# A change to a kernel

A Trainium2 kernel in raw Bass. Each change is traced through the code before it is run; then its result is given, and at the end why.

## The inputs

From the reference program:

~~~python
D_MODEL = 1024
BATCH = 1
SEQ = 128
DEPTH = 2
DEC_BATCH = 1
DEC_SEQ = 128
PAST_LEN = 128
GRID_W = 64
ROPE_THETA = 10000.0
NORM_EPS = 1e-6
Q_BLOCK = 128
RET_HEADS = 4
RET_QK_DIM = 64
RET_V_DIM = 64
RET_CHUNK = 128
DIFF_HEADS = 4
DIFF_QK_DIM = 32
DIFF_V_DIM = 2 * DIFF_QK_DIM
MLA_HEADS = 8
MLA_Q_LORA = 256
MLA_KV_LORA = 128
MLA_NOPE_DIM = 64
MLA_ROPE_DIM = 32
MLA_V_DIM = 64
RET_QK_W = RET_HEADS * RET_QK_DIM
RET_V_W = RET_HEADS * RET_V_DIM
DIFF_QK_W = DIFF_HEADS * 2 * DIFF_QK_DIM
DIFF_V_W = DIFF_HEADS * DIFF_V_DIM
MLA_V_W = MLA_HEADS * MLA_V_DIM
MIX_W = RET_V_W + DIFF_V_W + MLA_V_W
IN_SPLITS = (RET_QK_W, RET_QK_W, RET_V_W, RET_V_W, DIFF_QK_W, DIFF_QK_W, DIFF_V_W, MLA_Q_LORA, MLA_KV_LORA, MLA_ROPE_DIM)
IN_W = sum(IN_SPLITS)
N_EXPERTS = 64
TOP_K = 6
N_GROUPS = 8
TOPK_GROUPS = 4
EXPERT_FF = 256
SHARED_FF = 256
ROUTED_SCALE = 2.5
EXPERT_BLOCK = 128
kernel_name = 'hybrid_ret_diff_mla_moe_dit_step'
~~~

The reference program's inputs, by name, type and shape:

~~~text
x_prompt: float32 [1, 128, 1024]
x_sample: float32 [1, 128, 1024]
cache_diff_k: float32 [1, 2, 4, 128, 64]
cache_diff_v: float32 [1, 2, 4, 128, 64]
cache_mla_ckv: float32 [1, 2, 128, 128]
cache_mla_kpe: float32 [1, 2, 128, 32]
state_ret_fwd: float32 [1, 2, 4, 64, 64]
state_ret_bwd: float32 [1, 2, 4, 64, 64]
c: float32 [1, 1024]
c_ctx: float32 [1024]
w_ada: float32 [2, 1024, 6144]
b_ada: float32 [2, 6144]
norm_mix: float32 [2, 1024]
norm_ffn: float32 [2, 1024]
norm_final: float32 [1024]
w_in: float32 [2, 1024, 2208]
ret_decay_fwd: float32 [2, 4]
ret_decay_bwd: float32 [2, 4]
diff_lambda: float32 [2, 4, 32]
diff_subln: float32 [2, 64]
mla_q_norm: float32 [2, 256]
mla_w_uq: float32 [2, 256, 768]
mla_kv_norm: float32 [2, 128]
mla_w_ukv: float32 [2, 128, 1024]
w_out: float32 [2, 1024, 1024]
router_w: float32 [2, 1024, 64]
router_bias: float32 [2, 64]
exp_w_gate: float32 [2, 64, 1024, 256]
exp_w_up: float32 [2, 64, 1024, 256]
exp_w_down: float32 [2, 64, 256, 1024]
sh_w_gate: float32 [2, 1024, 256]
sh_w_up: float32 [2, 1024, 256]
sh_w_down: float32 [2, 256, 1024]
~~~

## The kernel

This version passes the check below. Parts that the changes do not touch are left out, as marked.

~~~python
import math
from contextlib import ExitStack
import numpy as np
import concourse.bass as bass
from concourse import mybir
F32 = mybir.dt.float32
BF16 = mybir.dt.bfloat16
I32 = mybir.dt.int32
U32 = mybir.dt.uint32
ALU = mybir.AluOpType
ACT = mybir.ActivationFunctionType
AX = mybir.AxisListType
P = 128
D = 1024
NC_ = D // P
G = 2
T = G * P
DEPTH = 2
# ... lines 19 to 21 left out
RET_H, RET_D = 4, 64
DIF_H, DIF_D, DIF_V = 4, 32, 64
MLA_H, MLA_N, MLA_R, MLA_V = 8, 64, 32, 64
MLA_QK = MLA_N + MLA_R
Q_LORA, KV_LORA = 256, 128
# ... lines 27 to 44 left out
CONSTS = ["ident", "ones", "rot_d", "rot_m", "cos_d", "sin_d", "cos_m", "sin_m", "fwd", "bwd", "before", "iota", "cols",
          "order"]
CO = {n: P * i for i, n in enumerate(CONSTS)}
COL = {"i+1": 0, "C-i": 1, "C-1-i": 2, "i": 3, "eps": 4, "sel": 5, "first": 13, "cap": 16}
FIRST_W = len(CONSTS) * P + G * NC_ + DEPTH * 6 * NC_ + 4 * NC_
LATE_W = 4 * 512 + DEPTH * (64 + 64 + KV_LORA + Q_LORA + 128 + 8)
# ... lines 51 to 99 left out
def stream_items():
# ... lines 101 to 103 left out
    for l in range(DEPTH):
# ... lines 105 to 123 left out
def trunk(nc, t, out):
    ctx = ExitStack()
    with ctx:
# ... lines 127 to 132 left out
        dn = sb("dn", [P, RING, 2, D])
        cst = sb("cst", [P, FIRST_W])
# ... lines 135 to 138 left out
        cond = cst[:, at:at + G * NC_].rearrange("p (g c) -> p g c", g=G)
        at += G * NC_
        b_ada = cst[:, at:at + DEPTH * 6 * NC_].rearrange("p (l s c) -> p l s c", l=DEPTH, s=6)
        at += DEPTH * 6 * NC_
        gains = cst[:, at:at + 4 * NC_].rearrange("p (a c) -> p a c", a=4)
        late = sb("late", [P, LATE_W])
        ckT = late[:, 0:512].rearrange("p (l c t) -> p l c t", l=DEPTH, c=2)
        cv = late[:, 512:1024].rearrange("p (l h e) -> p l h e", l=DEPTH, h=DIF_H)
        clT = late[:, 1024:1280].rearrange("p (l t) -> p l t", l=DEPTH)
        crT = late[0:MLA_QK, 1280:1536].rearrange("p (l t) -> p l t", l=DEPTH)
        s0 = late[:, 1536:2048].rearrange("p (l m d e) -> p l m d e", l=DEPTH, m=2, d=2)
        rows = late[:, 2048:LATE_W].rearrange("p (l n) -> p l n", l=DEPTH)
        condw = sb("condw", [P, NC_, 32])
        mod = sb("mod", [P, DEPTH, 6, NC_, G])
# ... lines 153 to 155 left out
        dec = sb("dec", [P, DEPTH, 8])
        decv = sb("decv", [P, 4, 4])
        nlam = sb("nlam", [P, DEPTH])
        small = sb("small", [P, 512])
        arena = sb("arena", [P, ARENA])
        flag_i = sb("flag_i", [1, DEPTH], I32)
        order_i = sb("order_i", [1, DEPTH, E], I32)
# ... lines 163 to 167 left out
        def split(ap, *sizes):
            o, parts = 0, []
            for n in sizes:
                parts.append(ap[:, o:o + n])
                o += n
            return parts
        kmT = carve(MLA_H * 3 * P).rearrange("p (h k t) -> p h k t", h=MLA_H, k=3)
        qmT = carve(MLA_H * T).rearrange("p (h t) -> p h t", h=MLA_H)
        vm = carve(3 * 512).rearrange("p (k n) -> p k n", k=3)
# ... lines 177 to 184 left out
        ckvT = carve(3 * P).rearrange("p (k t) -> p k t", k=3)
# ... lines 186 to 196 left out
        a_q, a_k, a_s = split(dn[:, 1].rearrange("p j n -> p (j n)"), 2 * T, 2 * T, 8 * P)
# ... lines 198 to 200 left out
        a_v, a_x, a_kd, a_dm = split(dn[:, 2].rearrange("p j n -> p (j n)"), G * 256, 4 * P, 2 * 256, 4 * P)
# ... lines 202 to 208 left out
        h_tok = carve(G * D).rearrange("p (g c t) -> p g c t", g=G, c=NC_)
        final_gain = carve(D)
# ... lines 211 to 215 left out
        yy = carve(D).rearrange("p (c t) -> p c t", c=NC_)
# ... lines 217 to 244 left out
        fifth_dn = carve(2 * D).rearrange("p (j n) -> p j n", j=2)
        fourth_dn = carve(2 * D).rearrange("p (j n) -> p j n", j=2)
        PS = ctx.enter_context(nc.psum_tensor("PS", [P, 8, 512], F32))
        def C(name, w=P, parts=P):
            return cst[0:parts, CO[name]:CO[name] + w]
        def col(name, w=1):
            o = CO["cols"] + COL[name]
            return cst[:, o:o + w]
        ident = C("ident")
# ... lines 254 to 266 left out
            u = ap.unsqueeze(axis)
            s = list(u.shape)
            s[axis] = n
            return u.to_broadcast(s)
        names = """const_in x_in small_in gain_in router_in router_done weights_used store_done
            gate_done up_done down_done sh_down order_ready sh_dn_in fixed_dn_in last_fixed_in
            quad_gate_in quad_up_in quad_dn_in pair_gate_in pair_up_in pair_dn_in
            cond_ready caches_placed
            ada_r ada_sel ada_mod
            sq_ready sq_summed ss_ready std_ready rstd_ready rstd_spread xn_ready h_a h_d amp_ready
            proj qk_ready rv_ready dq_ready dk_ready cq_raw latent_std cqn_ready ckvn_ready
            decay_args decay_exps
            t_latents cqT_ready ckvT_ready
            ret_s sT_ready ret_x cross_ready t_k ktok_ready d_rot d_roped uq qm_ready
            ret_o ret_sum ret_std ret_mixed kv_p kv_ready kpe_rot kpe_roped q_rot q_roped
            ukv_k km_a km_rows ukv_v vm_ready
            s_half s_ready nb_ready exp_done p_scaled dt_turned dt_out pt_turned pt_even pt_odd pv_done o_done dif_sum dif_std dif_normed
            t_mix mixT_a mixT_d wo_done x_bank
# ... lines 285 to 291 stand in the diff
               "w sel pe xg silu hid out y".split()} for l in range(DEPTH)]
        items = stream_items()
        number = {it: n for n, it in enumerate(items)}
        ends = [number[("shared", l, 0)] + 1 for l in range(DEPTH)]
        starts = [0] + ends[:-1]
        item_slot, expert_slot = {}, []
        for l in range(DEPTH):
            off = 0 if l == 0 else expert_slot[l - 1][1]
            for n in range(starts[l], ends[l]):
                item_slot[n] = (off + n - starts[l]) % RING
            expert_slot.append([(off + ends[l] - starts[l] + j) % RING for j in range(RING)])
        loaded_at, cum, fixed_at = {}, [0] * RING, []
        for l in range(DEPTH):
            for n in range(starts[l], ends[l]):
                cum[item_slot[n]] += 32 if items[n][0] in ("shared", "mla") else 16
                loaded_at[items[n]] = cum[item_slot[n]]
            for j in range(RING - 1):
                cum[expert_slot[l][j]] += 32
# ... lines 310 to 315 left out
                                                                      third * THIRD:(third + 1) * THIRD]
        items_ada = [("ada", n // 12, n % 12) for n in range(12 * DEPTH)]
        ada_flushed = (0, 4, 16)
        stores_in_layer = 6
        def ada_here(step, l, *places):
            for at in places:
                for n in ADA_AT[l].get(at, []):
                    step(n)
        PIECE_AT = {2: 1, 3: 2, 0: 3, 1: 4}
        def projected(eng, l, k, part):
            if part == 0:
                eng.wait_ge(S["proj"], 4 * l + PIECE_AT[k])
            else:
                eng.wait_ge(S["weights_used"], number[("w_in", l, k)] + 1)
        STEPS = (((0, 1), (2, 3), (4, 5), (6,), (7,)), ((0, 1), (2, 3), (4, 5), (6, 7)))
        def steps_of(k):
            return STEPS[(k + 1) % 2]
        def x_steps(k):
# ... lines 334 to 339 stand in the diff
        NEG_MAX, SUM, MAX, INV_SUM = range(4)
        def maps_of(i):
            return 8 if i % 3 == 0 else 4
        def unit_bank(i):
            return 2 * (i % 2)
        def unit_scale(i):
            return (DIF_D if i < 3 else MLA_QK) ** -0.5
        def map_at(i, j):
            w = 8 * P // maps_of(i)
            return PS[:, unit_bank(i) + j % 2, j // 2 * w:j // 2 * w + w]
        def unit_small(i, what):
            o = 340 + 16 * what + 8 * (i % 2)
            return small[:, o:o + maps_of(i)]
        def chain(eng, own):
            count = [0]
            def link(ins):
                count[0] += 1
                ins.then_inc(own, 1)
# ... lines 358 to 371 left out
        def over_loads(sp, l):
            o = ov[l]
            with sp.If(over_flag(sp, l) > 0):
                sp.wait_ge(S["up_done"], ROUNDS * (l + 1) - 1)
                sp.wait_ge(S["down_done"], ROUNDS * (l + 1) - 1)
                with sp.Fori(0, E) as e:
                    sp.wait_ge(o["pe"], e * (PE_STEPS * OW) + BEFORE)
                    x = expert_in(sp, l, bass.ds(e, 1))
                    for half, name in enumerate(("gate", "up")):
                        sp.dma_start(gu[:, expert_slot[l][1], half * NC_ * FF:(half + 1) * NC_ * FF],
# ... lines 382 to 389 left out
        def _(sp):
            def gate_or_up(l, x, half):
                return t[f"exp_w_{('gate', 'up')[half]}"][l, bass.ds(x, 1)].rearrange("e (p c) n -> (e p) (c n)", c=NC_)
            def down(l, x):
                return t["exp_w_down"][l, bass.ds(x, 1)].rearrange("e (p j) n -> (e p) (j n)", j=2)
            def gu_block(j, l, half):
                if j == RING:
                    return (fifth_gate, fifth_up)[half]
                if j == RING - 1 and half == 1:
                    return fourth_up
                return gu[:, expert_slot[l][j], half * NC_ * FF:(half + 1) * NC_ * FF]
            def dn_block(j):
                return (dn[:, j] if j < RING - 1 else (fourth_dn, fifth_dn)[j - RING + 1]).rearrange("p j n -> p (j n)")
            def load_fixed(j, l):
                slot = expert_slot[l][j]
                for half in range(2):
                    sp.dma_start(gu_block(j, l, half), gate_or_up(l, j, half)).then_inc(gu_loaded[slot], 16)
# ... lines 407 to 421 left out
            sp.dma_start(cst[:, :], t["packed_first"]).then_inc(S["const_in"], 16)
            for l in range(DEPTH):
                for n in range(starts[l], ends[l]):
# ... lines 425 to 454 left out
                    else:
                        for half, name in enumerate(("gate", "up")):
                            sp.dma_start(gu[:, slot, half * NC_ * FF:(half + 1) * NC_ * FF],
# ... lines 458 to 474 left out
                for half in range(2):
                    sp.dma_start(gu_block(RING, l, half), gate_or_up(l, FIXED - 1, half)).then_inc(S["last_fixed_in"], 16)
# ... lines 477 to 526 left out
        def _(pool):
# ... lines 528 to 533 left out
            for l in range(DEPTH):
# ... lines 535 to 539 left out
                pool.tensor_copy(ckvT[:, 1, :], clT[:, l])
                pool.tensor_copy(kpeT[0:MLA_QK, 1, :], crT[:, l]).then_inc(S["caches_placed"], 1)
        @block.scalar
        def _(act):
            link, settle = chain(act, S["act_own"])
# ... lines 545 to 549 left out
            def ada(n):
# ... lines 551 to 555 left out
                A(rada[:, :], PS[:, 7, :], ACT.Copy).then_inc(S["ada_r"], 1)
                settle("ada_r")
            def norm(k):
                if k % 2:
                    A(small[:, 500:501], col("eps"), ACT.Sqrt)
                for b, cs in enumerate(steps_of(k)):
# ... lines 562 to 565 left out
                    A(hT[:, cs[0]:cs[-1] + 1, :], xT[:, cs[0]:cs[-1] + 1, :], ACT.Square).then_inc(S["sq_ready"], len(cs))
                act.wait_ge(S["ss_ready"], k + 1)
                sums = (small[:, 0:G], PS[:, 5, 0:2 * G:2]) if k % 2 else (small[:, 0:T], PS[:, 5, 0:T])
                A(*sums, ACT.Sqrt, bias=col("eps"), scale=1.0 / D).then_inc(S["std_ready"], 1)
# ... lines 570 to 576 left out
                for c in range(NC_):
                    act.wait_ge(S["xn_ready"], NC_ * k + c + 1)
                    A(hT[:, c, 0:P], xn[:, c, 0:P], ACT.Identity, scale=amp[:, w, c, 0:1],
                      bias=mod[:, l, 3 * w, c, 0:1]).then_inc(S["h_a"], 1)
            for l in range(DEPTH):
                U0 = UNITS * l
                def exps(i):
                    act.wait_ge(S["nb_ready"], U0 + i + 1)
                    w = 8 * P // maps_of(i)
                    for j in range(maps_of(i)):
                        ins = A(prob[:, i % 2, j * w:j * w + w], map_at(i, j), ACT.Exp,
                                bias=unit_small(i, NEG_MAX)[:, j:j + 1], scale=unit_scale(i),
                                accum_out=unit_small(i, SUM)[:, j:j + 1])
                    ins.then_inc(S["exp_done"], 1)
                def turned_maps(i):
                    act.wait_ge(S["dt_turned"], 3 * l + i + 1)
                    A(probT[:, i % 2, 0:4], PS[:, unit_bank(i), :].rearrange("p (t q) -> p t q", t=4),
                      ACT.Copy).then_inc(S["dt_out"], 1)
                def odd_half(i):
                    act.wait_ge(S["pt_turned"], 2 * (3 * l + i - 2))
                    A(probT[:, i % 2, 4:8], PS[:, unit_bank(i) + 1, :].rearrange("p (t q) -> p t q", t=4),
                      ACT.Copy).then_inc(S["pt_odd"], 1)
                def store(dst, src):
                    act.dma_start(dst, src).then_inc(S["store_done"], 16)
                    stores.append(dst)
                stores = []
                norm(2 * l)
                projected(act, l, 2, 0)
                A(dqT, PS[:, 4, :].rearrange("p (c t) -> p c t", c=2), ACT.Copy).then_inc(S["dq_ready"], 1)
                act.wait_ge(S["small_in"], 16)
                A(small[:, 260:268], r_dec(l), ACT.Exp)
                act.wait_ge(S["decay_args"], 2 * l + 1)
                A(small[:, 300:302], small[:, 298:300], ACT.Exp).then_inc(S["decay_exps"], 1)
                def values_and_latent(g):
                    projected(act, l, 3, g)
                    link(A(squares, PS[:, 4 + g, 256:512], ACT.Square, accum_out=small[:, 304 + g:305 + g]))
                    A(dv_tok[:, g], PS[:, 4 + g, 0:256], ACT.Copy)
                    A(cqn[:, g], PS[:, 4 + g, 256:512], ACT.Copy).then_inc(S["cq_raw"], 1)
                values_and_latent(0)
                exps(0)
# ... lines 617 to 622 stand in the diff
                    link(A(squares[:, 0:128], PS[:, 4, 256 * g:256 * g + 128], ACT.Square,
                           accum_out=small[:, 310 + g:311 + g]))
                A(small[:, 306:308], small[:, 304:306], ACT.Sqrt, bias=col("eps"), scale=1.0 / Q_LORA)
                A(small[:, 312:314], small[:, 310:312], ACT.Sqrt, bias=col("eps"),
                  scale=1.0 / KV_LORA).then_inc(S["latent_std"], 1)
                A(small[:, 501:502], col("eps"), ACT.Exp)
                turned_maps(1)
# ... lines 630 to 640 stand in the diff
                      ACT.Copy).then_inc(S["qm_ready"], 1)
                queries(0)
                queries(1)
                turned_maps(2)
                ada_here(ada, l, "UQ")
                queries(2)
                queries(3)
                act.wait_ge(S["decay_args"], 2 * l + 2)
                A(decv[:, :, :], decv[:, :, :], ACT.Exp)
                A(dmat, dmat, ACT.Exp).then_inc(S["decay_exps"], 1)
                ada_here(ada, l, "UK")
                for h in range(MLA_H):
                    if h % 2 == 0:
                        act.wait_ge(S["ukv_k"], 4 * l + h // 2 + 1)
                    at = 64 * (h % 2)
                    A(kmT[0:64, h], PS[at:at + 64, k_bank(h // 2), 0:3 * P].rearrange("p (k t) -> p k t", k=3),
                      ACT.Copy).then_inc(S["km_a"], 1)
                for k in range(3):
                    if k < 2:
# ... lines 660 to 666 stand in the diff
                act.wait_ge(S["cq_raw"], 2 * l + 2)
                store(out["diff_v"][0, l].rearrange("h t d -> t h d"),
                      dv_tok[:, 0].rearrange("p (h d) -> p h d", h=DIF_H))
                act.wait_ge(S["ckvn_ready"], l + 1)
                store(out["mla_ckv"][0, l], ckvn[:, 0])
                store(out["mla_kpe"][0, l], kpe[:, 0, MLA_N:])
                projected(act, l, 0, 0)
                A(qT, PS[:, 5, :].rearrange("p (c t) -> p c t", c=2), ACT.Copy).then_inc(S["qk_ready"], 1)
                odd_half(3)
                ada_here(ada, l, "P0a")
                projected(act, l, 0, 1)
                A(kT, PS[:, 4, :].rearrange("p (c t) -> p c t", c=2), ACT.Copy,
                  scale=RET_D ** -0.5).then_inc(S["qk_ready"], 1)
                odd_half(4)
                ada_here(ada, l, "P0b")
                exps(5)
                act.wait_ge(S["dif_sum"], l + 1)
                A(small[:, 478:486], small[:, 470:478], ACT.Sqrt, bias=col("eps"),
                  scale=1.0 / DIF_V).then_inc(S["dif_std"], 1)
                def value_and_gate(g):
                    projected(act, l, 1, g)
                    A(v_tok[:, g], PS[:, 5 - g, 0:256], ACT.Copy)
# ... lines 689 to 695 left out
                A(mixT[:, 2:4, :], PS[:, 3, :].rearrange("p (k t) -> p k t", k=2), ACT.Copy).then_inc(S["mixT_a"], 1)
                act.wait_ge(S["ret_sum"], l + 1)
                A(small[:, 328:336], small[:, 320:328], ACT.Sqrt, bias=col("eps"),
                  scale=1.0 / RET_D).then_inc(S["ret_std"], 1)
                act.wait_ge(S["kv_p"], l + 1)
                A(kv_out[0:64], PS[0:64, 4, :].rearrange("p (d h e) -> p d h e", d=2, h=4),
                  ACT.Copy).then_inc(S["kv_ready"], 1)
# ... lines 703 to 711 left out
                if l == DEPTH - 1:
                    act.dma_start(final_gain, t["norm_final"].partition_broadcast(P)).then_inc(S["gain_in"], 16)
                for g in range(G):
                    act.wait_ge(S["t_h"], 2 * l + g + 1)
                    A(h_tok[:, g], PS[:, 2 * g:2 * g + 2, :].rearrange("p b (c t) -> p (b c) t", c=4), ACT.Copy
                      ).then_inc(S["h_tok_a"], 1)
                def results(n):
                    half = slice(64 * n, 64 * n + 64)
                    return A(yy[:, :, half], PS[:, 7 - n, :].rearrange("p (t c) -> p c t", c=NC_), ACT.Copy)
                act.wait_ge(S["counted"], l + 1)
                A(turned_in, PS[0:E, 7, :].rearrange("p (a t) -> p a t", a=4), ACT.Copy).then_inc(S["turned_masks"], 1)
# ... lines 723 to 726 left out
                A(xg[:, 0:4], PS[:, 4, :].rearrange("p (c t) -> p c t", c=4), ACT.Copy).then_inc(S["xg_a"], 1)
                def hidden_and_results(m, u, last=False):
                    act.wait_ge(S["up_done"], m * 2 + (r0 + u + 1))
                    A(sact, PS[:, 5, 0:FF], ACT.Silu).then_inc(S["silu_ready"], 1)
                    if not last:
                        act.wait_ge(S["gathered"], m * 4 + (2 * (g0 + u + 1) + 1))
                        A(xg[:, 0:4], PS[:, 4, :].rearrange("p (c t) -> p c t", c=4), ACT.Copy).then_inc(S["xg_a"], 1)
                    for n in range(2):
                        act.wait_ge(S["down_a" if n == 0 else "down_done"], m * 2 + (r0 + u + 1))
                        results(n).then_inc(S["y_out"], 1)
# ... lines 737 to 739 left out
                    for u in (2, 3):
                        hidden_and_results(m, u)
                hidden_and_results(TURNS - 1, 2)
                o = ov[l]
                with act.If(over_flag(act, l) > 0):
                    with act.Fori(0, E) as e:
                        for w in range(OW):
                            act.wait_ge(o["pe"], e * (PE_STEPS * OW) + (PE_STEPS * w + GATHERED))
                            A(over_xg[:, 0:4], PS[:, 4, :].rearrange("p (c t) -> p c t", c=4), ACT.Copy
                              ).then_inc(o["xg"], 1)
                            act.wait_ge(o["pe"], e * (PE_STEPS * OW) + (PE_STEPS * w + UPPED))
                            A(sact, PS[:, 5, 0:FF], ACT.Silu).then_inc(o["silu"], 1)
                            for n in range(2):
                                act.wait_ge(o["pe"], e * (PE_STEPS * OW) + (PE_STEPS * w + DOWNED + n))
                                results(n).then_inc(o["y"], 1)
                hidden_and_results(TURNS - 1, 3, last=True)
            for b in range(4):
# ... lines 757 to 765 stand in the diff
                act.dma_start(out[name][0], y_tok[:, g]).then_inc(S["store_done"], 16)
            act.wait_ge(S["store_done"], 16 * (stores_in_layer * DEPTH + 2))
        @block.vector
        def _(v):
            link, settle = chain(v, S["dve_own"])
            tt, ts, stt = v.tensor_tensor, v.tensor_scalar, v.scalar_tensor_tensor
            v.wait_ge(S["x_in"], 16)
            v.wait_ge(S["const_in"], 16)
            def ada(third):
                la, q = divmod(third, 3)
                v.wait_ge(S["ada_sel"], third + 1)
                tt(mod[:, la, 2 * q:2 * q + 2], PS[:, 6, 0:32].rearrange("p (s c g) -> p s c g", s=2, g=G),
                   bc(b_ada[:, la, 2 * q:2 * q + 2], 3, G), ALU.add).then_inc(S["ada_mod"], 1)
                settle("ada_mod")
            def ada_lag(l, *places):
                for at in places:
                    for n in ADA_AT[l].get(at, []):
                        if n % 4 == 0 and n not in ada_flushed:
                            ada(n // 4 - 1)
            def amplify(k):
                l, w = divmod(k, 2)
                v.wait_ge(S["ada_mod"], (1, 4, 4, 6)[k])
# ... lines 788 to 792 left out
            def norm(k):
                v.wait_ge(S["std_ready"], k + 1)
                l, w = divmod(k, 2)
                if k % 2:
                    v.reciprocal(small[:, G:2 * G], small[:, 0:G]).then_inc(S["rstd_ready"], 1)
                    v.wait_ge(S["rstd_spread"], l + 1)
                    factors = PS[:, 5, T:2 * T]
                else:
                    link(v.reciprocal(small[:, 0:T], small[:, 0:T]))
                    factors = small[:, 0:T]
# ... lines 803 to 821 left out
            for l in range(DEPTH):
# ... lines 823 to 865 left out
                def results(i):
                    n = maps_of(i)
                    v.wait_ge(S["pv_done"], U0 + i + 1)
                    heads, at = (od[:, 0], 470) if i == 0 else (od[:, 1, 128 * (i - 1):128 * i], 472 + 2 * i)
                    tt(heads.rearrange("p (h e) -> p h e", e=DIF_V),
                       PS[:, unit_bank(i), 0:32 * n].rearrange("p (h e) -> p h e", e=DIF_V),
                       bc(unit_small(i, INV_SUM)[:, 0:n:2], 2, DIF_V), ALU.mult).then_inc(S["o_done"], 1)
                    settle("o_done")
                    link(tt(osq[:, 0:32 * n], heads, heads, ALU.mult))
                    ins = v.tensor_reduce(small[:, at:at + n // 2], osq[:, 0:32 * n].rearrange("p (h e) -> p h e", e=DIF_V),
                                          AX.X, ALU.add)
                    if i == 2:
                        ins.then_inc(S["dif_sum"], 1)
                        settle("dif_sum")
                    else:
                        link(ins)
# ... lines 882 to 891 left out
                prod = small[:, 404:468].rearrange("p (a d) -> p a d", a=2)
                link(tt(prod, lam_r[:, :, 0], lam_r[:, :, 1], ALU.mult))
                v.tensor_reduce(small[:, 298:300], prod, AX.X, ALU.add).then_inc(S["decay_args"], 1)
# ... lines 895 to 900 left out
                link(tt(nlam[:, l:l + 1], small[:, 301:302], small[:, 300:301], ALU.subtract))
# ... lines 902 to 917 left out
                v.reciprocal(small[:, 314:316], small[:, 306:308])
                link(v.reciprocal(small[:, 316:318], small[:, 312:314]))
                for g in range(G):
                    ins = stt(cqn[:, g], cqn[:, g], small[:, 314 + g:315 + g], r_qn(l), ALU.mult, ALU.mult)
                ins.then_inc(S["cqn_ready"], 1)
                for g in range(G):
                    stt(ckvn[:, g], PS[:, 4, 256 * g:256 * g + 128], small[:, 316 + g:317 + g], r_kvn(l), ALU.mult, ALU.mult)
# ... lines 925 to 927 left out
                results(0)
                ada_lag(l, "P4")
                negated_max(2)
                results(1)
                combined(2)
                link(ts(dec[:, l], small[:, 260:268], -1.0, None, ALU.mult))
                for k, (c, o) in enumerate((("i+1", 0), ("C-i", 4), ("C-1-i", 0), ("i", 4))):
                    link(ts(decv[:, k], dec[:, l, o:o + 4], col(c), None, ALU.mult))
                for h in range(RET_H):
                    dst = dmat[:, h % 2, h // 2]
                    link(ts(dst, C("fwd"), dec[:, l, h:h + 1], None, ALU.mult))
                    ins = stt(dst, C("bwd"), dec[:, l, 4 + h:5 + h], dst, ALU.mult, ALU.add)
                    if h < RET_H - 1:
                        link(ins)
                    else:
                        ins.then_inc(S["decay_args"], 1)
                        settle("decay_args")
                ada_lag(l, "UQ")
                rp = slice(0, MLA_QK)
                v.wait_ge(S["kpe_rot"], l + 1)
                rope(kpeT[rp, 2], PS[rp, 3, 0:P], C("cos_m", parts=MLA_QK), C("sin_m", parts=MLA_QK), rtmp[rp, 0:P],
                     "kpe_roped")
                for b in range(2):
                    v.wait_ge(S["q_rot"], 2 * l + b + 1)
# ... lines 952 to 960 stand in the diff
                scaled(3)
                scaled(4)
                ada_lag(l, "M")
                even_half(3)
                ada_lag(l, "P0a")
                latent_results(3)
                even_half(4)
                ada_lag(l, "P0b")
                negated_max(5)
                scaled(5)
                v.wait_ge(S["dif_std"], l + 1)
                std = small[:, 478:486]
                link(v.reciprocal(std, std))
                heads = od.rearrange("p g (h e) -> p g h e", h=DIF_H)
                link(tt(heads, heads, bc(std.rearrange("p (g h) -> p g h", g=G), 3, DIF_V), ALU.mult))
                for g in range(G):
                    ins = stt(mix[:, g, 256:512].rearrange("p (h e) -> p h e", h=DIF_H), heads[:, g], 1.0 - lam_init,
# ... lines 978 to 1004 left out
                v.tensor_reduce(small[:, 320:328], rtmp.rearrange("p (a e) -> p a e", e=RET_D), AX.X,
# ... lines 1006 to 1008 left out
                link(v.reciprocal(small[:, 328:336], small[:, 328:336]))
                link(tt(work.rearrange("p (a e) -> p a e", e=RET_D), work.rearrange("p (a e) -> p a e", e=RET_D),
                        bc(small[:, 328:336], 2, RET_D), ALU.mult))
# ... lines 1012 to 1024 left out
                v.wait_ge(S["ada_mod"], ADA_BY[l])
                def add_squares(cs, last=False):
                    v.wait_ge(S["sq_ready"], NC_ * (2 * l + 1) + cs[-1] + 1)
# ... lines 1028 to 1084 left out
                stt(key_row, PS[0:E, 4, 2 * E:3 * E], float(P), cst[0:E, order:order + E], ALU.mult, ALU.add)
                link(stt(key_col, PS[0:E, 6, 0:1], float(P), col("first")[0:E], ALU.mult, ALU.add))
                r0, g0, s0_ = ROUNDS * l, ROUNDS * l, ROUNDS * l
                def iota_of(n):
                    return bc(bc(cst[:, CO["iota"]:CO["iota"] + P // n], 1, n), 1, G)
# ... lines 1090 to 1103 left out
                ts(chosen, cst[0:E, order + E:order + 2 * E], rank, None, ALU.is_equal).then_inc(S["ranked"], 1)
# ... lines 1105 to 1119 left out
                link(tt(over, PS[0:1, 0, 256 + E:256 + 2 * E], col("cap", E)[0:1], ALU.subtract))
# ... lines 1121 to 1159 left out
                with v.If(over_flag(v, l) > 0):
                    with v.Fori(0, E) as e:
                        for w in range(OW):
# ... lines 1163 to 1165 left out
                            cap = cst[:, bass.ds(e + (CO["cols"] + COL["cap"]), 1)]
                            ts(fl[:, 0:2], p_ap, cap, float(-P * w), ALU.subtract, ALU.add).then_inc(o["sel"], 1)
                            v.wait_ge(o["sel"], e * (3 * OW) + (3 * w + 1))
                            tt(onehot[0], bc(C("iota"), 1, G), bc(fl[:, 0:2], 2, P), ALU.is_equal).then_inc(o["sel"], 1)
                            v.wait_ge(o["sel"], e * (3 * OW) + (3 * w + 2))
                            tt(over_gated, onehot[0], bc(w_ap, 2, P), ALU.mult).then_inc(o["sel"], 1)
                            v.wait_ge(o["pe"], e * (PE_STEPS * OW) + (PE_STEPS * w + GATHERED + 1))
                            v.tensor_copy(over_xg[:, 4:8], PS[:, 4, :].rearrange("p (c t) -> p c t", c=4)
                                          ).then_inc(o["xg"], 1)
                            v.wait_ge(o["silu"], e * OW + (w + 1))
                            tt(hh, sact, PS[:, 5, FF:2 * FF], ALU.mult).then_inc(o["hid"], 1)
                            v.wait_ge(o["pe"], e * (PE_STEPS * OW) + (PE_STEPS * w + TURNED))
                            turned_out().then_inc(o["out"], 1)
                hidden_and_choice(TURNS - 1, 3, None, None)
                for c in range(NC_):
                    if c % 2 == 0:
                        v.wait_ge(S["combined"], 4 * l + c // 2 + 1)
                    for g in range(G):
                        tk = slice(g * P, g * P + P)
                        ins = stt(xT[:, c, tk], PS[:, c // 2, (c % 2) * T + g * P:(c % 2) * T + g * P + P],
                                  mod[:, l, 5, c, g:g + 1], xT[:, c, tk], ALU.mult, ALU.add)
# ... lines 1187 to 1195 stand in the diff
            for g in range(G):
                stt(y_tok[:, g].rearrange("p (t c) -> p c t", c=NC_),
                    PS[:, 4 + 2 * g:6 + 2 * g, :].rearrange("p b (c t) -> p (b c) t", c=4), small[:, 6 + g:7 + g],
                    final_gain.rearrange("p (t c) -> p c t", c=NC_), ALU.mult, ALU.mult).then_inc(S["y_done"], 1)
        @block.tensor
        def _(pe):
            mmul = pe.matmul
            def turn(dst, src, parts=P):
                return pe.transpose(dst, src, ident[0:parts, 0:parts])
            pe.wait_ge(S["const_in"], 16)
            def piece(it):
                n = number[it]
                pe.wait_ge(gu_loaded[item_slot[n]], loaded_at[it])
                return gu[:, item_slot[n], :]
            def ada_select(third):
                pe.wait_ge(S["ada_r"], third + 1)
                if third > 0:
                    pe.wait_ge(S["ada_mod"], third)
                for c in range(4):
                    ins = mmul(PS[:, 6, 0:32].rearrange("p (j c g) -> p c j g", j=4, c=4)[:, c], rada[:, c * P:c * P + P],
                               col("sel", 8), start=True, stop=True)
                ins.then_inc(S["ada_sel"], 1)
            def ada(n, flush=False):
                w = piece(items_ada[n])
                third, quarter = divmod(n, 4)
                if quarter == 0 and third > 0:
                    pe.wait_ge(S["ada_r"], third)
                wv = w.rearrange("p (c n) -> p c n", c=2)
                for c in range(2):
                    for j in range(4):
                        ins = mmul(PS[32 * j:32 * j + 32, 7, :], condw[:, 2 * quarter + c, :], wv[:, c, 512 * j:512 * j + 512],
                                   start=(quarter == 0 and c == 0), stop=(quarter == 3 and c == 1))
                ins.then_inc(S["weights_used"], 1)
                if quarter == 0 and n not in ada_flushed:
# ... lines 1230 to 1238 stand in the diff
                        if any(c == cs[0] for cs in steps_of(k)):
                            pe.wait_ge(S["sq_ready"], NC_ * k + [cs[-1] for cs in steps_of(k) if c == cs[0]][0] + 1)
                        ins = mmul(PS[:, 5, 0:T], C("ones"), hT[:, c], start=(c == 0), stop=(c == NC_ - 1))
                    ins.then_inc(S["ss_ready"], 1)
# ... lines 1243 to 1248 stand in the diff
                ins.then_inc(S["ss_ready"], 1)
                fill(1)
                pe.wait_ge(S["rstd_ready"], k // 2 + 1)
                for g in range(G):
                    ins = mmul(PS[:, 5, T + g * P:T + g * P + P], small[:, G + g:G + g + 1].to_broadcast([P, P]), ident,
                               start=True, stop=True)
                ins.then_inc(S["rstd_spread"], 1)
                fill(2)
            def project(bank, o, lhs, rhs, fresh=None):
                for k in range(NC_):
                    if fresh is not None:
                        pe.wait_ge(S["h_a"], NC_ * fresh + k + 1)
                        pe.wait_ge(S["h_d"], NC_ * fresh + k + 1)
                    ins = mmul(PS[0:lhs(k).shape[-1], bank, o:o + rhs(k).shape[-1]], lhs(k), rhs(k), start=(k == 0),
                               stop=(k == NC_ - 1))
                return ins
            for l in range(DEPTH):
                norm(2 * l)
                if l == 0:
                    pe.wait_ge(S["cond_ready"], 1)
                    pe.wait_ge(S["std_ready"], 1)
# ... lines 1270 to 1273 left out
                def wcol(w, a, n, width=512):
                    wv = w[:, 0:NC_ * width].rearrange("p (c n) -> p c n", c=NC_)
                    return lambda k: wv[:, k, a:a + n]
# ... lines 1277 to 1279 left out
                def differential_scores(i, half):
                    if half:
# ... lines 1282 to 1286 left out
                    for r in (2 * half, 2 * half + 1):
# ... lines 1288 to 1292 left out
                    ins.then_inc(S["s_ready" if half else "s_half"], 1)
# ... lines 1294 to 1315 left out
                def values(i):
# ... lines 1317 to 1330 left out
                    else:
                        for pair in range(maps_of(i) // 2):
                            for k in range(nk):
                                for j in (2 * pair, 2 * pair + 1):
                                    h = j + (4 if i == 5 else 0)
                                    at = 64 * (j % 2)
                                    ins = mmul(PS[at:at + 64, unit_bank(i), pair * P:pair * P + P],
                                               vm[:, k if i == 3 else k + 1, 64 * h:64 * h + 64],
# ... lines 1339 to 1405 left out
                rm = cst[0:MLA_QK, CO["rot_m"]:CO["rot_m"] + MLA_QK]
# ... lines 1407 to 1409 left out
                    mmul(PS[0:MLA_QK, 5 - b, :], rm, qmT[0:MLA_QK, 4 * b:4 * b + 4, P:T], start=True,
                         stop=True).then_inc(S["q_rot"], 1)
                values(2)
                ada_here(ada, l, "UK")
                for b in range(MLA_H // 2):
                    if b == 1:
                        pe.wait_ge(S["o_done"], U0 + 2)
                    if b == 2:
                        pe.wait_ge(S["kpe_roped"], l + 1)
                    if b == 3:
                        pe.wait_ge(S["km_a"], MLA_H * l + 2)
                    for h in (2 * b, 2 * b + 1):
                        at = 64 * (h % 2)
                        ins = mmul(PS[at:at + 64, k_bank(b), 0:3 * P], w_ukv[:, 128 * h:128 * h + 64],
                                   ckvT.rearrange("p k t -> p (k t)"), start=True, stop=True)
                    ins.then_inc(S["ukv_k"], 1)
                wv = w_ukv.rearrange("p (h n) -> p h n", h=MLA_H)[:, :, MLA_N:]
                for k in range(3):
# ... lines 1428 to 1443 stand in the diff
                turns(3)
                ada_here(ada, l, "P0a")
                for c in range(2):
                    ins = project(4, c * T, wcol(w, 256 + 128 * c, 128), all_tok)
                ins.then_inc(S["weights_used"], 1)
                values(3)
                turns(4)
                ada_here(ada, l, "P0b")
                latent_scores(5)
                w = piece(("w_in", l, 1))
                pe.wait_ge(S["qk_ready"], 2 * l + 1)
                project(5, 0, tok(0), wcol(w, 0, 512)).then_inc(S["proj"], 1)
                values(4)
                ada_here(ada, l, "P1a")
                turns(5)
                pe.wait_ge(S["qk_ready"], 2 * l + 2)
                pe.wait_ge(S["o_done"], U0 + 5)
                for g in range(G):
# ... lines 1462 to 1477 left out
                def turn_mix(b, bank):
                    for k in (2 * b, 2 * b + 1):
                        for g in range(G):
                            ins = turn(PS[:, bank, ((k % 2) * 2 + g) * P:((k % 2) * 2 + g + 1) * P],
# ... lines 1482 to 1525 left out
                for c in range(NC_):
                    if c < 5:
                        ins = project_out(c, theirs, False, True)
                    else:
                        if c == 6:
                            pe.wait_ge(S["ada_mod"], ADA_BY[l])
# ... lines 1532 to 1550 left out
                def shared_part(bank, u, j, ks):
                    for k in ks:
                        ins = mmul(PS[:, bank, j * T:j * T + T], w[:, u, k, j], hT[:, k, :], start=(k == 0),
# ... lines 1554 to 1568 left out
                mmul(PS[0:2, 2, 0:E], cst[0:E, CO["cols"] + COL["i"]:CO["cols"] + COL["i"] + 2], chosen, start=True,
# ... lines 1570 to 1578 left out
                def gather(b, half):
                    for c in range(4 * half, 4 * half + 4):
# ... lines 1581 to 1624 left out
                def expert_round(m, u, gus, dns, gates_in, ups_in, downs_in, last=False, between=None):
# ... lines 1626 to 1629 left out
                    for half, loads in enumerate((gates_in, ups_in)):
                        for loaded, count in loads:
                            pe.wait_ge(loaded, count)
                        for k in range(NC_):
                            for h, weights in enumerate(gus):
                                ins = mmul(PS[w * h:w * h + w, 5, FF * half:FF * half + FF], xg[:, k, w * h:w * h + w],
                                           weights[half][:, k], start=(k == 0), stop=(k == NC_ - 1))
                        ins.then_inc(S["up_done" if half else "gate_done"], 1)
# ... lines 1638 to 1718 left out
            for g in range(G):
                for c in range(NC_):
                    if g == 0 and c % 2 == 0:
                        pe.wait_ge(S["x_bank"], x_steps(2 * DEPTH - 1) + c // 2 + 1)
                    ins = turn(PS[:, 4 + 2 * g + c // 4, (c % 4) * P:(c % 4) * P + P], xT[:, c, g * P:g * P + P])
                    if c % 4 == 3:
                        ins.then_inc(S["turned_y"], 1)
_OUTS = [("y_prompt", (1, P, D)), ("y_sample", (1, P, D)), ("diff_k", (1, DEPTH, DIF_H, P, 2 * DIF_D)),
         ("diff_v", (1, DEPTH, DIF_H, P, DIF_V)), ("mla_ckv", (1, DEPTH, P, KV_LORA)),
         ("mla_kpe", (1, DEPTH, P, MLA_R)), ("ret_fwd", (1, DEPTH, RET_H, RET_D, RET_D)),
         ("ret_bwd", (1, DEPTH, RET_H, RET_D, RET_D))]
# ... lines 1730 to 1732 left out
def laid_out(i):
# ... lines 1734 to 1740 left out
    kpe = np.zeros((P, DEPTH, P), np.float32)
    kpe[MLA_N:MLA_QK] = i["cache_mla_kpe"][0].transpose(2, 0, 1)
    k = i["cache_diff_k"][0].reshape(DEPTH, 2, 2, P, 2 * DIF_D).transpose(2, 4, 0, 1, 3)
    states = np.stack([i[n][0].reshape(DEPTH, 2, 2, RET_D, RET_D) for n in ("state_ret_fwd", "state_ret_bwd")])
    rows = np.concatenate([i[n].reshape(DEPTH, -1) for n in ("router_bias", "diff_subln", "mla_kv_norm", "mla_q_norm",
# ... lines 1746 to 1757 left out
def kernel(**inputs):
# ... lines 1759 to 1770 left out
    return tuple(r.results[0][f"out_{name}"] for name, _ in _OUTS)
~~~

## The check

Each version is built for the chip and then run in the instruction-level simulator with its race detector on. The run must end, and the outputs must be finite and agree with the reference within bounds. A version can fail by a data race, a semaphore race, a deadlock, NaN or inf, wrong values, a read of memory that it has not written, or a refusal by the build. The simulator fills memory that was never written with NaN and refuses most reads of bytes that still belong to an earlier tile.

## Change 1, to the kernel above

~~~diff
--- before.py
+++ after.py
@@ -285,7 +285,7 @@
             sig_exp routed weighed tallied placed counted turned_masks ranked ordered sorted flag_ready t_h h_tok_a sh_gate sh_silu sh_h
             zeroed sel_ready gated_ready gathered xg_a xg_b silu_ready hid_ready turned turn_out down_a y_out
             combined
-            turned_y y_sq y_ms y_std y_done act_own dve_own""".split()
+            turned_y y_ms y_done act_own dve_own""".split()
         S = {n: sem(n) for n in names}
         gu_loaded = [sem(f"gu_loaded{j}") for j in range(RING)]
         ov = [{n: sem(f"over{l}_{n}") for n in
@@ -334,6 +334,8 @@
             return sum(len(steps_of(i)) for i in range(1, k + 1))
         def k_bank(h):
             return 1 + h % 3
+        def v_bank(k):
+            return (5, 4, 6)[k]
         def wo_bank(c):
             return (0, 0, 1, 1, 3, 3, 6, 7)[c]
         UNITS = 6
@@ -617,6 +619,7 @@
                 values_and_latent(1)
                 turned_maps(0)
                 exps(1)
+                A(small[:, 500:501], col("eps"), ACT.Sqrt)
                 ada_here(ada, l, "P2", "P3")
                 act.wait_ge(S["weights_used"], number[("w_in", l, 4)] + 1)
                 for g in range(G):
@@ -630,11 +633,11 @@
                 ada_here(ada, l, "P4")
                 act.wait_ge(S["t_latents"], 2 * l + 1)
                 A(cqT, PS[:, 5, :].rearrange("p (c t) -> p c t", c=2), ACT.Copy).then_inc(S["cqT_ready"], 1)
-                exps(2)
                 act.wait_ge(S["t_latents"], 2 * l + 2)
                 A(ckvT[:, 0:3:2, :], PS[:, 4, 0:2 * P].rearrange("p (k t) -> p k t", k=2), ACT.Copy)
                 A(kpeT[0:MLA_QK, 0:3:2, :], PS[0:MLA_QK, 4, 2 * P:4 * P].rearrange("p (k t) -> p k t", k=2),
                   ACT.Copy).then_inc(S["ckvT_ready"], 1)
+                exps(2)
                 def queries(b):
                     act.wait_ge(S["uq"], 4 * l + b + 1)
                     A(qmT[0:MLA_QK, 2 * b:2 * b + 2, :], PS[0:MLA_QK, 5 - b % 2, :].rearrange("p (h t) -> p h t", h=2),
@@ -660,7 +663,7 @@
                         act.wait_ge(S["ukv_v"], 2 * l + k + 1)
                     else:
                         act.wait_ge(S["weights_used"], number[("mla", l, 0)] + 1)
-                    A(vm[:, k], PS[:, 5 - k % 2, :], ACT.Copy).then_inc(S["vm_ready"], 1)
+                    A(vm[:, k], PS[:, v_bank(k), :], ACT.Copy).then_inc(S["vm_ready"], 1)
                 exps(3)
                 exps(4)
                 ada_here(ada, l, "M")
@@ -757,9 +760,9 @@
                 g, half = divmod(b, 2)
                 act.wait_ge(S["turned_y"], b + 1)
                 A(hT[:, 2 * b:2 * b + 2, :].rearrange("p c t -> p (c t)"), PS[:, 4 + b, :], ACT.Square,
-                  accum_out=small[:, 2 * g + half:2 * g + half + 1]).then_inc(S["y_sq"], 1)
+                  accum_out=small[:, 2 * g + half:2 * g + half + 1]).then_inc(S["sq_ready"], 1)
             act.wait_ge(S["y_ms"], 1)
-            A(small[:, 6:8], small[:, 4:6], ACT.Sqrt, bias=col("eps"), scale=1.0 / D).then_inc(S["y_std"], 1)
+            A(small[:, 6:8], small[:, 4:6], ACT.Sqrt, bias=col("eps"), scale=1.0 / D).then_inc(S["std_ready"], 1)
             y_tok = arena[:, 0:G * D].rearrange("p (g n) -> p g n", g=G)
             for g, name in enumerate(("y_prompt", "y_sample")):
                 act.wait_ge(S["y_done"], g + 1)
@@ -952,9 +955,9 @@
                     rope(qmT[rp, 4 * b:4 * b + 4, P:T], PS[rp, 5 - b, :].rearrange("p (h t) -> p h t", h=4),
                          bc(C("cos_m", parts=MLA_QK), 1, 4), bc(C("sin_m", parts=MLA_QK), 1, 4),
                          rtmp[rp, :].rearrange("p (h t) -> p h t", h=4), "q_roped")
-                results(2)
                 v.tensor_copy(kmT[64:96], bc(kpeT[64:96], 1, MLA_H)).then_inc(S["km_rows"], 1)
                 settle("km_rows")
+                results(2)
                 ada_lag(l, "UK")
                 negated_max(3)
                 negated_max(4)
@@ -1187,9 +1190,9 @@
                     if c % 2:
                         ins.then_inc(S["x_bank"], 1)
                         settle("x_bank")
-            v.wait_ge(S["y_sq"], 4)
+            v.wait_ge(S["sq_ready"], 2 * DEPTH * NC_ + 4)
             tt(small[:, 4:6], small[:, 0:4:2], small[:, 1:4:2], ALU.add).then_inc(S["y_ms"], 1)
-            v.wait_ge(S["y_std"], 1)
+            v.wait_ge(S["std_ready"], 2 * DEPTH + 1)
             link(v.reciprocal(small[:, 6:8], small[:, 6:8]))
             v.wait_ge(S["gain_in"], 16)
             y_tok = arena[:, 0:G * D].rearrange("p (g n) -> p g n", g=G)
@@ -1230,9 +1233,9 @@
                     ada_select(third - 1)
                 if flush:
                     ada_select(third)
-            def fill(n):
+            def fill(n, bank=7):
                 for _ in range(n):
-                    mmul(PS[:, 7, :], ident, cst[:, 0:512], start=True, stop=True)
+                    mmul(PS[:, bank, :], ident, cst[:, 0:512], start=True, stop=True)
             def norm(k):
                 if k % 2 == 0:
                     for c in range(NC_):
@@ -1243,6 +1246,7 @@
                     if k in ADA_NORM:
                         ada(ADA_NORM[k])
                     return
+                fill(2, bank=5)
                 pe.wait_ge(S["sq_summed"], k // 2 + 1)
                 for g in range(G):
                     ins = mmul(PS[:, 5, 2 * g:2 * g + 2], hT[:, 0, g * P:g * P + P], C("ones", 2), start=True, stop=True)
@@ -1428,16 +1432,16 @@
                     if k < 2:
                         pe.wait_ge(S["q_roped"], 2 * l + k + 1)
                     else:
-                        pe.wait_ge(S["vm_ready"], 3 * l + 1)
-                    mmul(PS[:, 5 - k % 2, :], ckvT[:, k], wv, start=True, stop=True
+                        pe.wait_ge(S["ada_mod"], (2, 4)[l])
+                    mmul(PS[:, v_bank(k), :], ckvT[:, k], wv, start=True, stop=True
                          ).then_inc(S["weights_used"] if k == 2 else S["ukv_v"], 1)
                 pe.wait_ge(S["km_a"], MLA_H * (l + 1))
                 pe.wait_ge(S["km_rows"], l + 1)
                 latent_scores(3)
                 latent_scores(4)
+                pe.wait_ge(S["vm_ready"], 3 * l + 3)
                 ada_here(ada, l, "M")
                 w = piece(("w_in", l, 0))
-                pe.wait_ge(S["vm_ready"], 3 * l + 3)
                 for c in range(2):
                     ins = project(5, c * T, wcol(w, 128 * c, 128), all_tok)
                 ins.then_inc(S["proj"], 1)
~~~

### Trace

1. The hunks in order:
   - `names`: `y_sq` and `y_std` are removed.
   - `v_bank(k)` is added, giving banks 5, 4, 6.
   - Scalar: `A(small[:, 500:501], col("eps"), ACT.Sqrt)` is added after `exps(1)`.
   - Scalar: `exps(2)` moves behind the `ckvT` and `kpeT` copies.
   - Scalar: the `vm` copies read `v_bank(k)`.
   - Scalar tail: `sq_ready` and `std_ready` are incremented in place of the removed names.
   - Vector: the `kmT[64:96]` copy moves ahead of `results(2)`.
   - Vector tail: the waits become `sq_ready >= 36` and `std_ready >= 5`.
   - Tensor: `fill` takes a bank, and the odd norms add `fill(2, bank=5)` before `sq_summed`.
   - Tensor: the third value matmul goes to bank 6 behind `ada_mod >= (2, 4)[l]`, and `vm_ready >= 3l+3` moves ahead of `ada_here(ada, l, "M")`.

2. Tail counts. Each `norm(k)` on Scalar adds `len(cs)` per step. `STEPS[1]` has 2+2+2+2 = 8 and `STEPS[0]` has 2+2+2+1+1 = 8. The printed norm waits, `NC_ * k + ...` on Tensor and `NC_ * (2 * l + 1) + ...` on Vector, agree with 8 per norm. Four norms give 32, and the four closing Squares give 33 to 36. The wait is 2·2·8+4 = 36, so it needs all four. `std_ready` gains one per norm, 4 in all, then 5 at the tail; the wait is 5. Every printed increment of the two comes from Scalar, whose queue the Trainium skill calls strict FIFO. Could an old wait be met by a new increment? The last norm's Vector waits are 32 and 4, and the tail Squares wait on `turned_y`, which needs the final `x_bank` from Vector, after those waits. No ambiguity arises. No printed line still uses the removed names.

3. The added Sqrt writes one column of `small` and reads a constant. Column 500 is otherwise written by the odd norm, many cross-engine waits later on the same engine. `exps(1)` writes its sums at 340+16+8 = 364 and onward, so nothing overlaps. The later `small[:, 501:502]` is a different column. sqrt(1e-6) is finite. This is a table preload and changes no values.

4. `exps(2)` moved. Scalar now waits `t_latents >= 2l+2` before it gives `exp_done` for unit 2. Can Tensor's second latent turn depend on that exp? The turn needs `ckvn`, which Vector produces before `results(0)`, hence before `negated_max(2)` and `combined(2)`. So Vector does not close a cycle. On Tensor, only turning unit 2's maps needs its exponentials. Scalar takes `turned_maps(2)` after `queries(0)` and `queries(1)`, which suggests that turn stands later. The Tensor lines in between are left out; nothing printed puts the turn of unit 2 ahead of the latents.

5. Does the delay clobber data? `exps(2)` writes `prob[:, 0]` after its `nb_ready` wait as before, only later. Its scores stay in banks 0 and 1. `ckvT` and `kpeT` are read from bank 4, so the moved copies do not share a bank with it. `ckvT_ready` simply comes sooner.

6. `kmT[64:96]` moved. It reads `kpeT[64:96]`, all three key blocks. Blocks 0 and 2 are written by Scalar ahead of `ckvT_ready`, and the Tensor rotation must read them before `kpe_rot`, for which Vector has waited. Block 2 is then roped by Vector itself, and two further ropes with cross-engine waits follow. Whether `rope` settles its last write is in a left-out line. Block 1 comes from the Pool copy under `caches_placed`, whose consumer is left out. The skipped `pv_done >= U0+3` brings in Tensor's work after `q_rot`, namely `values(2)`, which has no printed link to `kmT`.

7. Does the swap stall anything? The `km_rows` copy waits on no later Tensor event. `results(2)` follows and reads bank 0. During that time `ukv_k` uses `k_bank` = 1, 2, 3, 1, and its `o_done >= U0+2` needs only `results(1)`. `o_done` still rises in order. No cycle.

8. Value banks. k=0 writes bank 5 after `q_roped >= 2l+1`, whose rope read bank 5. k=1 writes bank 4 after `q_roped >= 2l+2`, whose rope read bank 4. k=2 now writes bank 6, so the old wait for the bank 5 copy is no longer needed. Scalar reads 5, 4, 6 through the same `v_bank`; for k=2 it waits `weights_used` at the mla item, incremented by that very matmul. All shapes are [128, 512] fp32, one bank.

9. Who else uses bank 6 then? `ada_select(third)` writes `PS[:, 6, 0:32]` and Vector's `ada(third)` reads it, then raises `ada_mod`. Entering the values in layer 0, `ada_mod >= 2` means thirds 0 and 1 have been read. It is sufficient if `ada(12)` is not issued by "UK", and it is satisfiable only if third 1 is selected by then, at `ada(8)`. `ADA_AT` is left out. Layer 0 has pieces 4 to 15 to place; one each over P2, P3, P4, UQ, UK puts 8 at UK, which fits the 2. In layer 1 the 4 requires that piece 20 come after UK. `amplify(2)` has already waited for 4, so that wait cannot hang.

10. Can waiting for `ada_mod = 2` deadlock Vector? `ada_lag(l, "UK")` stands after `results(2)`, which needs `pv_done` from `values(2)`, issued before the V matmuls. Vector gets there without needing V. Scalar's `ada_here(ada, l, "UK")` comes before the `vm` copies. This closes.

11. After V, the next selection can come at "M". The wait `vm_ready >= 3l+3` now stands ahead of it, so Scalar has finished reading bank 6. Scalar gives `vm_ready` before `exps(3)` and its own "M" work, so it does not need Tensor to pass the wait. `project(5, ...)` still stands behind the same wait. The moved wait is what makes the new bank safe on its far side.

12. `fill(2, bank=5)` in `norm(1)` and `norm(3)` precedes `sq_summed`. Could Scalar or Vector still be in bank 5? Printed readers are `qT` and `v_tok` with its gate; their data feeds retention and the mix that Tensor has already turned and projected. `wo_bank` is (0,0,1,1,3,3,6,7), so the residual reads still in flight avoid bank 5. Bank 7 would be in flight, bank 5 is not. `kv_out` reads bank 4. Some retention banks are left out.

13. The fills multiply `ident` by `cst[:, 0:512]`, loaded constants, with `start=True`. The following sums use `start=True` on the same queue. The Trainium skill, on PSUM, says a first matmul clears the bits and overwrites, so filler data cannot leak into columns 0:4. Scalar reads only after `ss_ready`. Matmuls complete in program order by the same skill's account of TensorE.

14. Weighing: no printed line yields a fault. The riskiest new access is the bank 6 value matmul. It is guarded before by `ada_mod >= (2, 4)[l]` and after by `vm_ready >= 3l+3` ahead of "M". The residual doubt is the unseen `ADA_AT` placement and the unseen Tensor order around the second latent turn. The forecast is a pass.

Verdict before the run: it passes the check (chance of passing: 77 in 100).

### Result

The version passed the check. It also gave the right result on a Trainium2 chip.

## Why change 1 passed

A near version failed with a data race:

~~~text
PsumBankConflict: PSUM bank conflict (core 0): DVE READ(PS) and the earlier PE WRITE(PS) both use PSUM bank 7, partitions 0-31, and nothing orders them: the earlier instruction is PE instruction #514 and engine DVE is only synchronized with PE instructions through #512.
Prior Instruction I-3617 :  PE Matmult out=[dt.float32@PS_set+3584:[[4096, 128], [1, 512]]] in=[dt.float32@cst_set:[[1936, 128], [1, 512]], dt.float32@cst_set:[[1936, 128], [1, 128]]] start_tensor_calc=True stop_tensor_calc=True tile_size=(128, 128) tile_position=(0, 0) 
[cut]
~~~

From that version to this one:

~~~diff
--- before.py
+++ after.py
@@ -286,5 +286,5 @@
             zeroed sel_ready gated_ready gathered xg_a xg_b silu_ready hid_ready turned turn_out down_a y_out
             combined
-            turned_y y_sq y_ms y_std y_done act_own dve_own""".split()
+            turned_y y_ms y_done act_own dve_own""".split()
         S = {n: sem(n) for n in names}
         gu_loaded = [sem(f"gu_loaded{j}") for j in range(RING)]
@@ -761,7 +761,7 @@
                 act.wait_ge(S["turned_y"], b + 1)
                 A(hT[:, 2 * b:2 * b + 2, :].rearrange("p c t -> p (c t)"), PS[:, 4 + b, :], ACT.Square,
-                  accum_out=small[:, 2 * g + half:2 * g + half + 1]).then_inc(S["y_sq"], 1)
+                  accum_out=small[:, 2 * g + half:2 * g + half + 1]).then_inc(S["sq_ready"], 1)
             act.wait_ge(S["y_ms"], 1)
-            A(small[:, 6:8], small[:, 4:6], ACT.Sqrt, bias=col("eps"), scale=1.0 / D).then_inc(S["y_std"], 1)
+            A(small[:, 6:8], small[:, 4:6], ACT.Sqrt, bias=col("eps"), scale=1.0 / D).then_inc(S["std_ready"], 1)
             y_tok = arena[:, 0:G * D].rearrange("p (g n) -> p g n", g=G)
             for g, name in enumerate(("y_prompt", "y_sample")):
@@ -1191,7 +1191,7 @@
                         ins.then_inc(S["x_bank"], 1)
                         settle("x_bank")
-            v.wait_ge(S["y_sq"], 4)
+            v.wait_ge(S["sq_ready"], 2 * DEPTH * NC_ + 4)
             tt(small[:, 4:6], small[:, 0:4:2], small[:, 1:4:2], ALU.add).then_inc(S["y_ms"], 1)
-            v.wait_ge(S["y_std"], 1)
+            v.wait_ge(S["std_ready"], 2 * DEPTH + 1)
             link(v.reciprocal(small[:, 6:8], small[:, 6:8]))
             v.wait_ge(S["gain_in"], 16)
@@ -1234,7 +1234,7 @@
                 if flush:
                     ada_select(third)
-            def fill(n):
+            def fill(n, bank=7):
                 for _ in range(n):
-                    mmul(PS[:, 7, :], ident, cst[:, 0:512], start=True, stop=True)
+                    mmul(PS[:, bank, :], ident, cst[:, 0:512], start=True, stop=True)
             def norm(k):
                 if k % 2 == 0:
@@ -1247,5 +1247,5 @@
                         ada(ADA_NORM[k])
                     return
-                fill(2)
+                fill(2, bank=5)
                 pe.wait_ge(S["sq_summed"], k // 2 + 1)
                 for g in range(G):
~~~

The added filler in the odd norms stands before `pe.wait_ge(S["sq_summed"], k // 2 + 1)`, so Tensor may run it while Vector still works on the output projection. `wo_bank` gives (0, 0, 1, 1, 3, 3, 6, 7): chunk 7 lies in bank 7, none in bank 5. `fill(2, bank=5)` therefore stays clear of those reads.

The near version had `fill(2)` there, writing `PS[:, 7, :]`. Its message names bank 7, a Matmult at offset 3584 = 7·512 with both inputs from `cst`, 512 and 128 wide: that is a fill. Vector was synchronized only through #512 and the fill is #514. The Vector read is likely the residual update of chunk 7; the message does not name the instruction, and that update is left out.

The older `fill(1)` also uses bank 7, but stands behind `sq_summed`, likely raised by Vector after its last residual read. The deciding rule is in the message: one bank, one set of 32 partitions, two engines, nothing ordering them. The Trainium skill's PSUM page gives the same bank and quadrant rule as a chip error. This version's chip run was right; no chip run of the near version is shown.

The trace in hindsight. The forecast was right. Step 12 decided it: bank 5 is absent from `wo_bank`. Of "Bank 7 would be in flight, bank 5 is not", the near run shows the first half and this version's pass agrees with the second. Step 14 nevertheless ranked the bank 6 matmul as riskiest.

Step 6 is false in "the Tensor rotation must read them": the rope takes `PS[rp, 3, 0:P]`, 128 columns, block 2 only; the same `ckvT_ready` follows the writes of blocks 0 and 2. Step 12's "Printed readers are qT and v_tok" is short: `cqT` and `vm[:, 0]` also read bank 5, earlier.

Steps 4, 6, 9 and 12 leaned on left-out lines; step 9's one piece per place was a guess. The pass settles those doubts for the simulator.

To carry over. When filler matmuls are moved or added ahead of a wait, list which PSUM banks other engines may still be reading at that point without the wait, and check that the filler's bank is none of them.
